# Low part of the rotary key: one full-width GpSimd subtraction, with the half-row layout built afterwards on VectorE

A Trainium2 kernel in raw Bass, reviewed for correctness before it was run.

## The reference

~~~python
import math
import jax, jax.numpy as jnp
from jax import lax
import numpy as np
D_MODEL = 1024
BATCH = 1
SEQ = 512
DEPTH = 2
DEC_BATCH = 1
DEC_SEQ = 64
PAST_LEN = 128
CHUNK = 64
Q_BLOCK = 128
DSA_Q_BLOCK = 32
NORM_EPS = 1e-6
SUBLN_EPS = 1e-5
N_EVEN = (DEPTH + 1) // 2
N_ODD = DEPTH // 2
MLA_HEADS = 8
MLA_NOPE = 128
MLA_ROPE = 64
MLA_V = 128
Q_LORA = 384
KV_LORA = 256
ROPE_THETA = 10000.0
MLA_SCALE = (MLA_NOPE + MLA_ROPE) ** -0.5
DIFF_HEADS = 8
DIFF_DIM = 64
DIFF_SCALE = DIFF_DIM ** -0.5
DIFF_QK = DIFF_HEADS * 2 * DIFF_DIM
DSA_HEADS = 8
DSA_DIM = 128
DSA_W = DSA_HEADS * DSA_DIM
DSA_SCALE = DSA_DIM ** -0.5
IDX_HEADS = 8
IDX_DIM = 64
IDX_SCALE = IDX_DIM ** -0.5 * IDX_HEADS ** -0.5
DSA_TOPK = 256
NUM_BUCKETS = 32
MAX_DISTANCE = 128
REL_HEADS = 8
D_FF = -(-8 * D_MODEL // (3 * 256)) * 256
IN_EVEN = Q_LORA + KV_LORA + MLA_ROPE + 3 * DIFF_QK
SPLIT_EVEN = [Q_LORA, Q_LORA + KV_LORA, Q_LORA + KV_LORA + MLA_ROPE,
              Q_LORA + KV_LORA + MLA_ROPE + DIFF_QK, Q_LORA + KV_LORA + MLA_ROPE + 2 * DIFF_QK]
MIX_EVEN = MLA_HEADS * MLA_V + DIFF_HEADS * 2 * DIFF_DIM
IN_ODD = 3 * DSA_W + IDX_HEADS * IDX_DIM + IDX_DIM + IDX_HEADS
SPLIT_ODD = [DSA_W, 2 * DSA_W, 3 * DSA_W, 3 * DSA_W + IDX_HEADS * IDX_DIM,
             3 * DSA_W + IDX_HEADS * IDX_DIM + IDX_DIM]
kernel_name = 'hybrid_mla_diff_dsa_streaming_step'
def _rmsnorm(x, g, eps=NORM_EPS):
    xf = x.astype(jnp.float32)
    y = xf * lax.rsqrt(jnp.mean(xf * xf, axis=-1, keepdims=True) + eps)
    return (y * g.astype(jnp.float32)).astype(x.dtype)
def _rope(x, pos):
    half = x.shape[-1] // 2
    inv = ROPE_THETA ** (-jnp.arange(half, dtype=jnp.float32) / half)
    ang = pos.astype(jnp.float32)[:, None] * inv[None, :]
    ang = ang.reshape((pos.shape[0],) + (1,) * (x.ndim - 3) + (half,))
    cos, sin = jnp.cos(ang), jnp.sin(ang)
    x1 = x[..., :half].astype(jnp.float32)
    x2 = x[..., half:].astype(jnp.float32)
    return jnp.concatenate([x1 * cos - x2 * sin, x2 * cos + x1 * sin], axis=-1).astype(x.dtype)
def _chunk_mask(q_pos, k_pos):
    return (k_pos[None, :] // CHUNK) <= (q_pos[:, None] // CHUNK)
def _t5_bucket(rel):
    nb = NUM_BUCKETS // 2
    max_exact = nb // 2
    ret = jnp.where(rel > 0, nb, 0)
    n = jnp.abs(rel)
    nf = jnp.maximum(n, 1).astype(jnp.float32)
    large = max_exact + (jnp.log(nf / max_exact) / math.log(MAX_DISTANCE / max_exact)
                         * (nb - max_exact)).astype(jnp.int32)
    large = jnp.minimum(large, nb - 1)
    return ret + jnp.where(n < max_exact, n, large)
def _rel_bias(rel, table):
    return table[_t5_bucket(rel)].astype(jnp.float32)
def _sweep(attend, q_pos, q_args, block):
    s = q_pos.shape[0]
    if s <= block or s % block:
        return attend(q_pos, *q_args)
    def one(i):
        start = i * block
        qp = lax.dynamic_slice_in_dim(q_pos, start, block)
        qs = [lax.dynamic_slice_in_dim(a, start, block, axis=1) for a in q_args]
        return attend(qp, *qs)
    out = jnp.moveaxis(lax.map(one, jnp.arange(s // block)), 0, 1)
    return out.reshape((out.shape[0], s) + out.shape[3:])
def _mla_attend(q_pos, q_nope, q_pe, k_nope, k_pe, v, k_pos):
    logits = (jnp.einsum('bqhd,bkhd->bhqk', q_nope, k_nope)
              + jnp.einsum('bqhr,bkr->bhqk', q_pe, k_pe)).astype(jnp.float32) * MLA_SCALE
    logits = jnp.where(_chunk_mask(q_pos, k_pos), logits, -jnp.inf)
    p = jax.nn.softmax(logits, axis=-1).astype(v.dtype)
    return jnp.einsum('bhqk,bkhd->bqhd', p, v)
def _diff_attend(q_pos, q, k, v, k_pos, rel_table, lam):
    k2 = k.reshape(k.shape[:3] + (2, DIFF_DIM))
    bias = jnp.moveaxis(_rel_bias(k_pos[None, :] - q_pos[:, None], rel_table), -1, 0)
    logits = jnp.einsum('bqhmd,bkhmd->bmhqk', q, k2).astype(jnp.float32) * DIFF_SCALE + bias
    logits = jnp.where(_chunk_mask(q_pos, k_pos), logits, -jnp.inf)
    p = jax.nn.softmax(logits, axis=-1)
    attn = (p[:, 0] - lam * p[:, 1]).astype(v.dtype)
    return jnp.einsum('bhqk,bkhd->bqhd', attn, v)
def _dsa_attend(q_pos, q, q_idx, w_idx, k, v, k_idx, k_pos, rel_table, top_k):
    dots = jnp.einsum('bqhd,bkd->bqhk', q_idx, k_idx)
    score = jnp.einsum('bqh,bqhk->bqk', w_idx, jax.nn.relu(dots)).astype(jnp.float32) * IDX_SCALE
    score = jnp.where(_chunk_mask(q_pos, k_pos), score, -jnp.inf)
    top_val, top_idx = lax.top_k(score, top_k)
    valid = top_val > -jnp.inf
    gather = jax.vmap(lambda rows, idx: rows[idx])
    k_sel = gather(k, top_idx)
    v_sel = gather(v, top_idx)
    rel = k_pos[top_idx] - q_pos[None, :, None]
    bias = jnp.moveaxis(_rel_bias(rel, rel_table), -1, 1)
    logits = jnp.einsum('bqhd,bqkhd->bhqk', q, k_sel).astype(jnp.float32) * DSA_SCALE + bias
    logits = jnp.where(valid[:, None], logits, -jnp.inf)
    p = jax.nn.softmax(logits, axis=-1).astype(v.dtype)
    return jnp.einsum('bhqk,bqkhd->bqhd', p, v_sel)
def _even_mixer(h, pos, past, w_in, g_q_lora, w_q_up, g_kv_lora, w_kv_up,
                lam_q1, lam_k1, lam_q2, lam_k2, g_subln, w_out, rel_table, lam_init):
    b, s, _ = h.shape
    q_lat, kv_lat, kpe_raw, dq, dk, dv = jnp.split(h @ w_in, SPLIT_EVEN, axis=-1)
    q = (_rmsnorm(q_lat, g_q_lora) @ w_q_up).reshape(b, s, MLA_HEADS, MLA_NOPE + MLA_ROPE)
    q_nope, q_pe = q[..., :MLA_NOPE], _rope(q[..., MLA_NOPE:], pos)
    ckv = _rmsnorm(kv_lat, g_kv_lora)
    kpe = _rope(kpe_raw, pos)
    dq = dq.reshape(b, s, DIFF_HEADS, 2, DIFF_DIM)
    dk = dk.reshape(b, s, DIFF_HEADS, 2 * DIFF_DIM)
    dv = dv.reshape(b, s, DIFF_HEADS, 2 * DIFF_DIM)
    new = (ckv, kpe, dk, dv)
    if past is None:
        ckv_all, kpe_all, dk_all, dv_all = new
    else:
        ckv_all, kpe_all, dk_all, dv_all = [jnp.concatenate([c, n], axis=1) for c, n in zip(past, new)]
    n_keys = ckv_all.shape[1]
    k_pos = jnp.arange(n_keys, dtype=jnp.int32)
    kv = (ckv_all @ w_kv_up).reshape(b, n_keys, MLA_HEADS, MLA_NOPE + MLA_V)
    k_nope, v_mla = kv[..., :MLA_NOPE], kv[..., MLA_NOPE:]
    a_out = _sweep(lambda qp, qn, qr: _mla_attend(qp, qn, qr, k_nope, kpe_all, v_mla, k_pos),
                   pos, (q_nope, q_pe), Q_BLOCK)
    lam = (jnp.exp(jnp.sum(lam_q1.astype(jnp.float32) * lam_k1.astype(jnp.float32)))
           - jnp.exp(jnp.sum(lam_q2.astype(jnp.float32) * lam_k2.astype(jnp.float32))) + lam_init)
    b_out = _sweep(lambda qp, qd: _diff_attend(qp, qd, dk_all, dv_all, k_pos, rel_table, lam),
                   pos, (dq,), Q_BLOCK)
    b_out = _rmsnorm(b_out, g_subln, SUBLN_EPS) * (1.0 - lam_init)
    mixed = jnp.concatenate([a_out.reshape(b, s, -1), b_out.reshape(b, s, -1)], axis=-1)
    return mixed @ w_out, new
def _odd_mixer(h, pos, past, w_in, w_out, rel_table):
    b, s, _ = h.shape
    q, k, v, q_idx, k_idx, w_idx = jnp.split(h @ w_in, SPLIT_ODD, axis=-1)
    q = q.reshape(b, s, DSA_HEADS, DSA_DIM)
    k = k.reshape(b, s, DSA_HEADS, DSA_DIM)
    v = v.reshape(b, s, DSA_HEADS, DSA_DIM)
    q_idx = q_idx.reshape(b, s, IDX_HEADS, IDX_DIM)
    new = (k, v, k_idx)
    if past is None:
        k_all, v_all, kidx_all = new
    else:
        k_all, v_all, kidx_all = [jnp.concatenate([c, n], axis=1) for c, n in zip(past, new)]
    n_keys = k_all.shape[1]
    k_pos = jnp.arange(n_keys, dtype=jnp.int32)
    top_k = min(DSA_TOPK, n_keys // 4)
    out = _sweep(lambda qp, qq, qi, wi: _dsa_attend(qp, qq, qi, wi, k_all, v_all, kidx_all, k_pos,
                                                     rel_table, top_k),
                 pos, (q, q_idx, w_idx), DSA_Q_BLOCK)
    return out.reshape(b, s, -1) @ w_out, new
def _swiglu(h, w_gate, w_up, w_down):
    return (jax.nn.silu(h @ w_gate) * (h @ w_up)) @ w_down
def setup_inputs(seed: int = 0) -> dict:
    key = jax.random.key(seed)
    ks = iter(jax.random.split(key, 40))
    def nrm(shape, scale):
        return jax.random.normal(next(ks), shape, jnp.float32) * scale
    def gain(shape):
        return 1.0 + 0.02 * jax.random.normal(next(ks), shape, jnp.float32)
    return {
        'x_prompt': nrm((BATCH, SEQ, D_MODEL), 1.0),
        'x_sample': nrm((DEC_BATCH, DEC_SEQ, D_MODEL), 1.0),
        'cache_mla_ckv': nrm((N_EVEN, DEC_BATCH, PAST_LEN, KV_LORA), 1.0),
        'cache_mla_kpe': nrm((N_EVEN, DEC_BATCH, PAST_LEN, MLA_ROPE), 1.0),
        'cache_diff_k': nrm((N_EVEN, DEC_BATCH, PAST_LEN, DIFF_HEADS, 2 * DIFF_DIM), 1.0),
        'cache_diff_v': nrm((N_EVEN, DEC_BATCH, PAST_LEN, DIFF_HEADS, 2 * DIFF_DIM), 1.0),
        'cache_dsa_k': nrm((N_ODD, DEC_BATCH, PAST_LEN, DSA_HEADS, DSA_DIM), 1.0),
        'cache_dsa_v': nrm((N_ODD, DEC_BATCH, PAST_LEN, DSA_HEADS, DSA_DIM), 1.0),
        'cache_dsa_kidx': nrm((N_ODD, DEC_BATCH, PAST_LEN, IDX_DIM), 1.0),
        'g_attn_even': gain((N_EVEN, D_MODEL)),
        'w_in_even': nrm((N_EVEN, D_MODEL, IN_EVEN), D_MODEL ** -0.5),
        'g_q_lora': gain((N_EVEN, Q_LORA)),
        'w_q_up': nrm((N_EVEN, Q_LORA, MLA_HEADS * (MLA_NOPE + MLA_ROPE)), Q_LORA ** -0.5),
        'g_kv_lora': gain((N_EVEN, KV_LORA)),
        'w_kv_up': nrm((N_EVEN, KV_LORA, MLA_HEADS * (MLA_NOPE + MLA_V)), KV_LORA ** -0.5),
        'lambda_q1': nrm((N_EVEN, DIFF_DIM), 0.1),
        'lambda_k1': nrm((N_EVEN, DIFF_DIM), 0.1),
        'lambda_q2': nrm((N_EVEN, DIFF_DIM), 0.1),
        'lambda_k2': nrm((N_EVEN, DIFF_DIM), 0.1),
        'g_diff_subln': gain((N_EVEN, 2 * DIFF_DIM)),
        'w_out_even': nrm((N_EVEN, MIX_EVEN, D_MODEL), MIX_EVEN ** -0.5),
        'g_attn_odd': gain((N_ODD, D_MODEL)),
        'w_in_odd': nrm((N_ODD, D_MODEL, IN_ODD), D_MODEL ** -0.5),
        'w_out_odd': nrm((N_ODD, DSA_W, D_MODEL), DSA_W ** -0.5),
        'rel_bias_table': nrm((NUM_BUCKETS, REL_HEADS), 0.2),
        'g_ffn': gain((DEPTH, D_MODEL)),
        'w_gate': nrm((DEPTH, D_MODEL, D_FF), D_MODEL ** -0.5),
        'w_up': nrm((DEPTH, D_MODEL, D_FF), D_MODEL ** -0.5),
        'w_down': nrm((DEPTH, D_FF, D_MODEL), D_FF ** -0.5),
        'g_final': gain((D_MODEL,)),
    }
def reference(x_prompt, x_sample, cache_mla_ckv, cache_mla_kpe, cache_diff_k, cache_diff_v,
              cache_dsa_k, cache_dsa_v, cache_dsa_kidx, g_attn_even, w_in_even, g_q_lora, w_q_up,
              g_kv_lora, w_kv_up, lambda_q1, lambda_k1, lambda_q2, lambda_k2, g_diff_subln,
              w_out_even, g_attn_odd, w_in_odd, w_out_odd, rel_bias_table, g_ffn, w_gate, w_up,
              w_down, g_final):
    xp, xs = x_prompt, x_sample
    past_len = cache_mla_ckv.shape[2]
    pos_p = jnp.arange(xp.shape[1], dtype=jnp.int32)
    pos_s = past_len + jnp.arange(xs.shape[1], dtype=jnp.int32)
    even_p, even_s, odd_p, odd_s = [], [], [], []
    for layer in range(DEPTH):
        if layer % 2 == 0:
            e = layer // 2
            lam_init = 0.8 - 0.6 * math.exp(-0.3 * layer)
            args = (w_in_even[e], g_q_lora[e], w_q_up[e], g_kv_lora[e], w_kv_up[e],
                    lambda_q1[e], lambda_k1[e], lambda_q2[e], lambda_k2[e], g_diff_subln[e],
                    w_out_even[e], rel_bias_table, lam_init)
            dp, st_p = _even_mixer(_rmsnorm(xp, g_attn_even[e]), pos_p, None, *args)
            past = (cache_mla_ckv[e], cache_mla_kpe[e], cache_diff_k[e], cache_diff_v[e])
            ds, st_s = _even_mixer(_rmsnorm(xs, g_attn_even[e]), pos_s, past, *args)
            even_p.append(st_p)
            even_s.append(st_s)
        else:
            o = layer // 2
            args = (w_in_odd[o], w_out_odd[o], rel_bias_table)
            dp, st_p = _odd_mixer(_rmsnorm(xp, g_attn_odd[o]), pos_p, None, *args)
            past = (cache_dsa_k[o], cache_dsa_v[o], cache_dsa_kidx[o])
            ds, st_s = _odd_mixer(_rmsnorm(xs, g_attn_odd[o]), pos_s, past, *args)
            odd_p.append(st_p)
            odd_s.append(st_s)
        xp = xp + dp
        xs = xs + ds
        xp = xp + _swiglu(_rmsnorm(xp, g_ffn[layer]), w_gate[layer], w_up[layer], w_down[layer])
        xs = xs + _swiglu(_rmsnorm(xs, g_ffn[layer]), w_gate[layer], w_up[layer], w_down[layer])
    y_prompt = _rmsnorm(xp, g_final)
    y_sample = _rmsnorm(xs, g_final)
    mla_ckv_p, mla_kpe_p, diff_k_p, diff_v_p = [jnp.stack(a) for a in zip(*even_p)]
    mla_ckv_s, mla_kpe_s, diff_k_s, diff_v_s = [jnp.stack(a) for a in zip(*even_s)]
    dsa_k_p, dsa_v_p, dsa_kidx_p = [jnp.stack(a) for a in zip(*odd_p)]
    dsa_k_s, dsa_v_s, dsa_kidx_s = [jnp.stack(a) for a in zip(*odd_s)]
    return (y_prompt, y_sample,
            mla_ckv_p, mla_kpe_p, diff_k_p, diff_v_p, dsa_k_p, dsa_v_p, dsa_kidx_p,
            mla_ckv_s, mla_kpe_s, diff_k_s, diff_v_s, dsa_k_s, dsa_v_s, dsa_kidx_s)
_drawn_inputs = setup_inputs
def setup_inputs(seed=0):
    import zlib
    import numpy as np
    out = dict(_drawn_inputs(seed))
    spreads = {}
    factors = {'g_q_lora': 4.784,
     'g_kv_lora': 2.686,
     'g_final': 25.021,
     'lambda_k1': 2.836,
     'lambda_k2': 3.714,
     'g_diff_subln': 5.082,
     'g_attn_odd': 2.702,
     'g_ffn': 3.305,
     'cache_dsa_v': 2.737}
    for name, (base, spread) in spreads.items():
        noise = np.random.default_rng([zlib.crc32(name.encode()), seed]).standard_normal(out[name].shape)
        drawn = base * np.exp(spread * noise) if base else spread * noise
        out[name] = __import__('jax').numpy.asarray(drawn.astype(out[name].dtype))
    for name, factor in factors.items():
        out[name] = (out[name] * factor).astype(out[name].dtype)
    return out
~~~

## The kernel before

This version failed with a data race:

~~~text
RaceCondition: Serialization hazard (Pool instruction with Q7 core 4 reading SBUF partitions 64-79 then Pool instruction with Q7 core 0 reading SBUF partitions 64-79): the earlier instruction is Pool instruction #39 and engine Pool is only synchronized with Pool instructions through #24 when the current instruction issues; two Q7 cores both reading, or both writing, the same 16 SBUF partitions at the same time can corrupt data and hang the Pool engine (seen on trn2 hardware). Make the Pool engine wait for the earlier instruction's completion before it issues the current one.
Earlier instruction:
I-16710 :  PL TensorTensor wait:S[job_hi]>=5 out=[dt.float32r@CKl_114_set+704:[[1408, 128], [1, 576]]] in=[dt.float32@YL_132_set+2304:[[2880, 128], [1, 576]], dt.float32@CKh_113_set+704:[[1408, 128], [1, 576]]] op=AluOpType.subtract  update:S[job_lo]++1
Current instruction:
I-16713 :  PL TensorTensor out=[dt.float32r@KPLO_108_set+45056:[[704, 64], [1, 576]]] in=[dt.float32@BO_87_set+73728:[[1152, 64], [1, 576]], dt.float32@KPEh_106_set+45056:[[704, 64], [1, 576]]] op=AluOpType.subtract  update:S[job_lo]++1
~~~

Parts that the change does not touch are left out, as marked.

~~~python
import math
from contextlib import ExitStack
import numpy as np
import concourse.bass as bass
from concourse import mybir
F32 = mybir.dt.float32
F32R = mybir.dt.float32r
BF16 = mybir.dt.bfloat16
ALU = mybir.AluOpType
ACT = mybir.ActivationFunctionType
P = 128
D = 1024
DT = D // P
SEQ, DEC, PAST = 512, 64, 128
CHUNK = 64
NT = SEQ + DEC
HALF = NT // 2
NK = NT + PAST
KHALF = NK // 2
QT = SEQ // P
TOK_TILES = QT + 1
NORM_EPS, SUBLN_EPS = 1e-6, 1e-5
HEADS = 8
HD = 128
Q_LORA, KV_LORA, ROPE = 384, 256, 64
QLT, KLT = Q_LORA // P, KV_LORA // P
MLA_SCALE = (HD + ROPE) ** -0.5
DIFF_DIM = 64
DIFF_SCALE = DIFF_DIM ** -0.5
DSA_SCALE = HD ** -0.5
IDX_DIM = 64
IDX_SCALE = IDX_DIM ** -0.5 * HEADS ** -0.5
LAM_INIT = 0.8 - 0.6 * math.exp(-0.3 * 0)
BUCKETS, MAX_DISTANCE = 32, 128
TOPK_PROMPT = min(256, SEQ // 4)
TOPK_SAMPLE = min(256, (PAST + DEC) // 4)
D_FF = 2816
FT = D_FF // P
PARTS = (12, 10)
EVEN_LAT = Q_LORA + KV_LORA + ROPE
ODD_IDX = 3 * HEADS * HD
UNIT = 8 * P
SLOTS_ATTENTION, SLOTS_FFN = 3, 4
AHEAD = 2
BIG = -1.0e30
TAKEN = -3.0e38
BIAS_W = SEQ + DEC + PAST
REL = SEQ + P
# ... lines 49 to 61 left out
LAYER_HEADS = (range(0, 16), range(16, 24))
ALL_HEADS = range(24)
# ... lines 64 to 78 left out
CHUNKS = {
# ... lines 80 to 82 left out
SLOTS = 8
# ... lines 84 to 88 left out
def build(nc, a, outs, scratch):
# ... lines 90 to 112 left out
    BIAS_AFTER = {i + 1: (2 * i, 2 * i + 1) for i in range(HEADS // 2)}
# ... lines 114 to 135 left out
    def plan_attention(h):
# ... lines 137 to 139 left out
        LONG, SHORT = 0, 1
# ... lines 141 to 247 left out
    IDX_TILES = (1, 2, 3, 4)
    EARLY_TILES, LATE_TILES = IDX_TILES[:2], IDX_TILES[2:]
    ROUNDS = max(TOPK_PROMPT, TOPK_SAMPLE) // 8
    LATE_ROUNDS = (8, 11, 14, ROUNDS)
# ... lines 252 to 297 left out
    with ctx:
# ... lines 299 to 315 left out
        X = sb("X", [P, DT, NT])
        XGh, XGl = sb("XGh", [P, DT, NT], F32R), sb("XGl", [P, DT, NT], F32R)
        RAW = [sb(f"RAW{i}", [P, UNIT]) for i in range(SLOTS_ATTENTION)]
        WH = [sb(f"WH{i}", [P, UNIT], F32R) for i in range(SLOTS_ATTENTION)]
        WL = [sb(f"WL{i}", [P, UNIT], F32R) for i in range(SLOTS_ATTENTION)]
# ... lines 321 to 325 left out
        RSTD = sb("RSTD", [P, NT])
        sq_off = cursor[0]
        SQ, SACC = sb("SQ", [P, NT]), sb("SACC", [P, NT])
        IDN, ONES = sb("IDN", [P, P]), sb("ONES", [P, P])
        IDB = sb("IDB", [P, P], BF16)
        MROW, MONE = sb("MROW", [P, P], BF16), sb("MONE", [P, CHUNK], BF16)
        NG = 5 * DT + QLT + KLT + 1
        GV = sb("GV", [P, NG])
        GSUB = sb("GSUB", [P, 1])
        LAM = sb("LAM", [P, 4])
        NLAM = sb("NLAM", [P, 1])
        STAT = sb("STAT", [P, 2, 16])
        SEED = sb("SEED", [P, 1])
        shared = cursor[0]
        RSTDQ = sb("RSTDQ", [P, NT])
# ... lines 341 to 347 left out
        BO = sb("BO", [P, 2, NT])
# ... lines 349 to 351 left out
        PR, SX = (PR0, PR1), (SX0, SX1)
# ... lines 353 to 355 left out
        YQ, YK, YV = sb("YQ", [P, NT]), sb("YK", [P, NK]), sb("YV", [P, NK])
# ... lines 357 to 360 left out
        VF = sb("VF", [P, TOK_TILES + 1, HD])
        keys_off = cursor[0]
        KF, KC = sb("KF", [P, TOK_TILES, HD]), sb("KC", [P, HD])
# ... lines 364 to 367 left out
        KPL = (KPLE, KPLO)
        (MH0, MH1), end2 = overlay(extras, ("MH0", [P, BIAS_W], F32), ("MH1", [P, BIAS_W], F32))
        MH = (MH0, MH1)
# ... lines 371 to 375 left out
        QP = (QPE, QPO)
# ... lines 377 to 407 left out
        def pb(name, cols):
            return ctx.enter_context(nc.psum_tensor(name, [P, cols], F32))
        ACC = [pb("ACC0", 1024), pb("ACC1", 1024)]
        S = [pb("S0", 512), pb("S1", 512)]
        T = [pb("T0", 512), pb("T1", 512)]
        def sem(name):
            return ctx.enter_context(nc.semaphore(name))
# ... lines 415 to 441 left out
        STAGE = (YK, YV)
# ... lines 443 to 489 left out
        GOFF = {0: 0, 1: DT, 2: 2 * DT, 3: 3 * DT, 4: 4 * DT}
        GQ, GKV, GS = 5 * DT, 5 * DT + QLT, 5 * DT + QLT + KLT
        XFIN = DT
        block = ctx.enter_context(nc.Block())
        @block.sync
        def _(sp):
# ... lines 496 to 530 left out
            def load_unit(*name):
# ... lines 532 to 534 left out
                if name[0] == "pe":
                    wq = a["w_q_up"][0]
                    half = ROPE // 2
                    for k in range(QLT):
# ... lines 539 to 542 left out
                        sp.dma_start(dst, pe).then_inc(loaded, 16)
                        sp.dma_start(dsw[:, :, 0:half], pe[:, :, half:ROPE]).then_inc(loaded, 16)
                        sp.dma_start(dsw[:, :, half:ROPE], pe[:, :, 0:half]).then_inc(loaded, 16)
                    return
                for off, n, src in unit_loads(name):
# ... lines 548 to 572 left out
            for o in (0, ROPE):
                sp.dma_start(CCK[:, KV_LORA + o:KV_LORA + o + ROPE], a["cache_mla_kpe"][0, 0]).then_inc(cc_in, 16)
            def prologue(g):
                if kind_of(g) == "mla":
# ... lines 577 to 581 left out
            def store_keys(g):
                sp.wait_ge(t_free, tr.made("v5", g))
                dst = ("diff_k", "dsa_k")[kind_of(g) == "dsa"]
                c = slice((g % HEADS) * HD, (g % HEADS + 1) * HD)
# ... lines 586 to 657 left out
        FREE = 2
# ... lines 659 to 661 left out
                body(i)
            if peel:
                body(DT // 2 - 1, True)
        def used_halves(layer, part):
            return DT * (len(PARTS) * layer + part)
        exps, exp_before, last_exp = Order(), {}, {}
        for h in ALL_HEADS:
            for t in range(TOK_TILES):
                for m in range(maps(h)):
                    exps.add(h, t, m)
                    exp_before[h, t, m] = last_exp.get(m)
                    last_exp[m] = exps.made(h, t, m)
        def job_of(name):
            w = name[0]
            if w == "qg":
                i = name[1]
                return YL[:, i, :], QGh[:, i, :], QGl[:, i, :]
            if w == "ckv":
                i = name[1]
                return YL[:, QLT + i, :], CKh[:, i, 0:NT], CKl[:, i, 0:NT]
            if w == "kpe":
                return BO[:, 0, :], KPEh[:, 0:NT], None
            if w == "qi":
                i = name[1]
                return BO[:, i % 2, :], QIh[:, i, :], QIl[:, i, :]
            g = name[1]
            if w == "q":
                return YQ[:, :], Qh[g % 2][:, :], Ql[g % 2][:, :]
            if w == "k":
                n = NK if kind_of(g) == "mla" else NT
                return YK[:, 0:n], Kh[:, 0:n], Kl[:, 0:n]
            if w == "v":
                return VF[:, :, :], Vh[:, :, :], Vl[:, :, :]
            if w == "o":
                return BO[:, g % 2, :], MIXh[:, g % 2, :], MIXl[:, g % 2, :]
        def job_source(name):
            w = name[0]
            if w in ("qg", "ckv"):
                return lat_ready, jobs.made(*name)
            if w == "kpe":
                return lat_ready, jobs.made(*name)
            if w == "qi":
                return acc_free, acc.made(*name)
# ... lines 705 to 737 left out
        def _(pe):
# ... lines 739 to 759 left out
                    pe.wait_ge(s_free, last_s(23 if i == 3 else 15))
                    pe.wait_ge(sum_read, i)
                pe.wait_ge(sacc, XFIN * i + XFIN)
                for b in range(2):
                    ins = pe.matmul(S[b][:, 0:HALF], ONES[:, :], SACC[:, b * HALF:(b + 1) * HALF], start=True, stop=True)
                ins.then_inc(sum_done, 1)
            def project_x(name, wname, k0, k1, norm, m=P, stride=P):
                out = open_pair(*name) if k0 == 0 else pair(acc.at(*name))
                wh, wl = unit_ready(*wname)
                for k in range(k0, k1):
                    if norm is not None:
                        pe.wait_ge(xg_lo, XFIN * norm + k + 1)
                    ins = k_tile(out, wh, wl, k * stride, m, XGh[:, k, :], XGl[:, k, :], k == 0, k == DT - 1)
                if k1 == DT:
                    ins.then_inc(acc_done, 1)
            def rotate_to_tokens(name):
                n = tr.at(*name)
                if n >= 2:
                    pe.wait_ge(t_free, n - 1)
                return T[n % 2]
            pe.wait_ge(c_in, 16 * 9)
            pe.wait_ge(setup_c, 8)
            out = open_pair("gv")
            pe.transpose(out[0:P, 0:NG], GR[0:NG, :], IDN[0:NG, 0:NG]).then_inc(acc_done, 1)
            for m in range(DT):
                pe.wait_ge(x_in[2 * m // DT], 32)
                out = open_pair("x", m)
                for t in range(QT):
                    pe.transpose(out[:, t * P:(t + 1) * P], XT[:, t, m * P:(m + 1) * P], IDN[:, :])
                pe.transpose(out[:, SEQ:NT], XT[0:DEC, QT, m * P:(m + 1) * P], IDN[0:DEC, 0:DEC]).then_inc(acc_done, 1)
            pe.wait_ge(b_in, 16 * 3)
            out = open_pair("vrow")
            pe.matmul(out[0:HEADS, 0:SEQ], TAB[:, :], OH[:, 0:SEQ], start=True, stop=True)
            pe.matmul(out[0:HEADS, SEQ:REL], TAB[:, :], OH[:, SEQ:REL], start=True, stop=True).then_inc(acc_done, 1)
            for i in range(QLT + KLT):
                project_x(("lat", i), ("lat", i), 0, DT, 0)
                if i == 0:
                    norm_sum(0)
                for h in BIAS_AFTER.get(i, ()):
                    pe.wait_ge(v_ld, 16)
                    out = open_pair("bias", h)
                    pe.matmul(out[:, 0:SEQ], JREV[:, :], NSK[:, h, :], start=True, stop=True).then_inc(acc_done, 1)
            project_x(("kp",), ("kp",), 0, DT, 0)
# ... lines 803 to 814 left out
            def latents_to_tokens():
                pe.wait_ge(job_hi, jobs.made("kpe"))
                for t in range(TOK_TILES):
                    out = rotate_to_tokens(("lat", t))
# ... lines 819 to 821 left out
                    pe.transpose(out[0:r, KLT * P:KLT * P + ROPE], BO[0:ROPE, 0, t * P:t * P + r],
                                 IDN[0:ROPE, 0:ROPE]).then_inc(t_done, 1)
            def latent_product(name, wname, first_col, stride, k0, k1, total, xh, xl, width):
                out = open_pair(*name) if k0 == 0 else pair(acc.at(*name))
# ... lines 826 to 848 left out
            def values_to_tokens(h):
# ... lines 850 to 856 left out
                if kind_of(h) == "mla":
                    pe.transpose(out[:, P:2 * P], YV[:, NT:NK], IDN[:, :]).then_inc(t_done, 1)
                else:
                    pe.transpose(out[0:DEC, P:2 * P], YK[:, SEQ:NT], IDN[:, :]).then_inc(t_done, 1)
            def head_scores(h, t):
                kind, r, w = kind_of(h), rows_of(t), keys_of(t)
                qh, ql = Qh[h % 2], Ql[h % 2]
                if t == 0:
                    pe.wait_ge(job_lo, jobs.made("k", h))
                    if kind == "mla":
                        pe.wait_ge(pe_lo, h // 2 + 1)
                    else:
                        pe.wait_ge(t_free, tr.made("kc", h))
                qc, kc = q_cols(t), k_cols(t)
                if kind == "diff":
# ... lines 872 to 922 left out
            def weighted_values(h):
                out = open_pair("pv", h)
                pe.wait_ge(t_free, tr.made("p", h, QT))
                pe.wait_ge(job_lo, jobs.made("v", h))
                for j in range(QT):
                    for part, (v, p) in enumerate(((Vh, PTh), (Vh, PTl), (Vl, PTh))):
# ... lines 929 to 939 left out
            def output_tile(p, m):
                out = open_pair("wo", p, m)
                wh, wl = unit_ready("wo", p, m // 4)
                if m == 0:
                    pe.wait_ge(job_lo, jobs.made("o", p + 1))
                for k in range(2):
                    ins = k_tile(out, wh, wl, k * 4 * P + (m % 4) * P, P, MIXh[:, k, :], MIXl[:, k, :], k == 0, k == 1)
# ... lines 947 to 1011 left out
            def prologue(g):
                if kind_of(g) == "mla":
                    pe.wait_ge(job_lo, jobs.made("qg", QLT - 1))
                    prepare(g, "pe", 0, QLT)
                    prepare(g, "ps", 0, QLT)
                    prepare(g, "q", 0, QLT)
                    latents_to_tokens()
                    pe.wait_ge(job_lo, jobs.made("ckv", KLT - 1))
                    pe.wait_ge(t_free, tr.made("cc"))
                    prepare(g, "k", 0, KLT)
                    prepare(g, "v", 0, KLT)
# ... lines 1023 to 1039 left out
            for t in range(TOK_TILES):
                out = rotate_to_tokens(("ki", t))
                r, n = rows_of(t), IDX_DIM + HEADS
                pe.transpose(out[0:r, 0:n], YK[0:n, t * P:t * P + r], IDN[0:n, 0:n]).then_inc(t_done, 1)
            pe.wait_ge(job_lo, jobs.made("qi", 3))
            pe.wait_ge(kidx_lo, 2)
            pe.wait_ge(t_free, tr.made("kic"))
            pe.wait_ge(sum_read, 3)
            for t in IDX_TILES:
# ... lines 1049 to 1065 left out
            def turn_result(t, c):
# ... lines 1067 to 1069 left out
                else:
                    pe.wait_ge(t_free, n - 1)
                for i in range(4):
                    m = 4 * c + i
# ... lines 1074 to 1089 left out
        def _(act):
# ... lines 1091 to 1101 left out
            def rotated_hi(g):
# ... lines 1103 to 1105 left out
                act.activation(QPE[0:ROPE, :], YQ[0:ROPE, :], ACT.Copy)
                act.activation(QPO[ROPE:P, :], YQ[ROPE:P, :], ACT.Copy).then_inc(pe_hi, 1)
            def job(*name):
                src, hi, _ = job_of(name)
# ... lines 1110 to 1160 left out
            job("kpe")
            act.wait_ge(t_done, tr.made("cc"))
            out = T[tr.at("cc") % 2]
            act.activation(CKh[:, :, NT:NK], out[:, 0:KLT * P].rearrange("p (i c) -> p i c", i=KLT), ACT.Copy)
            act.activation(KPEh[:, NT:NK], out[:, KLT * P:(KLT + 1) * P], ACT.Copy).then_inc(pt_hi, 1)
            def cached_keys_hi(g):
                act.wait_ge(t_done, tr.made("kc", g))
                if g:
                    act.wait_ge(s_done, last_s(g - 1))
                act.activation(Kh[:, NT:NK], T[tr.at("kc", g) % 2][:, 0:P], ACT.Copy).then_inc(pt_hi, 1)
            def exponents(h, t):
                kind, r, w = kind_of(h), rows_of(t), keys_of(t)
# ... lines 1173 to 1196 left out
            def b_square(h):
                act.wait_ge(acc_free, acc.made("pv", h))
                if h > 8:
                    act.wait_ge(acc_done, acc.made("bs", h - 1))
                act.activation(SQ[:, :], BO[:, h % 2, :], ACT.Square).then_inc(b_sq, 1)
            def b_root(p):
                act.wait_ge(rb_recip, p - 8 + 2)
# ... lines 1204 to 1307 left out
            act.wait_ge(t_done, tr.made("kic"))
            act.activation(KIh[:, NT:NK], T[tr.at("kic") % 2][:, 0:P], ACT.Copy).then_inc(pt_hi, 1)
            act.wait_ge(t_free, tr.made("ki", QT))
            act.dma_start(outs["dsa_kidx_prompt"].rearrange("(t p) d -> p t d", p=P), KIF[:, 0:QT, 0:IDX_DIM]).then_inc(kif_out, 16)
            act.dma_start(outs["dsa_kidx_sample"], KIF[0:DEC, QT, 0:IDX_DIM]).then_inc(kif_out, 16)
# ... lines 1313 to 1351 left out
        def _(dve):
            steps = [0]
            def link(ins):
                steps[0] += 1
                ins.then_inc(chain, 1)
                dve.wait_ge(chain, steps[0])
            def unit_lo(name):
# ... lines 1359 to 1364 left out
                dve.tensor_tensor(WL[slot][:, 0:n], RAW[slot][:, 0:n], WH[slot][:, 0:n].bitcast(F32),
                                  ALU.subtract).then_inc(w_lo, 1)
            def begin(*place):
                for name in splits[place]:
# ... lines 1369 to 1376 left out
            def x_lo(m, norm):
                gcol = GOFF[norm] + m
                dve.wait_ge(xg_hi, XFIN * norm + m + 1)
                dve.scalar_tensor_tensor(out=XGl[:, m, :], in0=X[:, m, :], scalar=GV[:, gcol:gcol + 1],
                                         in1=XGh[:, m, :].bitcast(F32), op0=ALU.mult, op1=ALU.subtract).then_inc(xg_lo, 1)
            def rstd(i):
                dve.wait_ge(sum_done, i + 1)
# ... lines 1384 to 1412 left out
            dve.wait_ge(lam_exp, 1)
            dve.tensor_scalar(NLAM[:, :], LAM[:, 3:4], LAM[:, 2:3], -LAM_INIT, ALU.subtract, ALU.add).then_inc(setup_d, 1)
            def bias_tile(h):
                st, out = STAGE[h % 2], pair(acc.at("bias", h))
# ... lines 1417 to 1437 left out
            dve.tensor_tensor(two(YK[:, 0:NT]), halves(pair(acc.at("ks"))), two(SIN[:, :]), ALU.mult).then_inc(acc_free, 1)
            for n, (name, width, dst) in enumerate(((("qsum",), Q_LORA, RSTDQ), (("ksum",), KV_LORA, SQ))):
                dve.wait_ge(acc_done, acc.made(*name))
                dve.tensor_scalar(two(dst[:, :]), halves(pair(acc.at(*name))), 1.0 / width, NORM_EPS,
                                  ALU.mult, ALU.add).then_inc(acc_free, 1)
            for i in range(QLT):
                dve.tensor_scalar(YL[:, i, :], YL[:, i, :], GV[:, GQ + i:GQ + i + 1], None, ALU.mult).then_inc(lat_ready, 1)
            dve.wait_ge(lat_root, 2)
            link(dve.reciprocal(SQ[:, :], SQ[:, :]))
            for i in range(KLT):
                dve.scalar_tensor_tensor(out=YL[:, QLT + i, :], in0=YL[:, QLT + i, :], scalar=GV[:, GKV + i:GKV + i + 1],
                                         in1=SQ[:, :], op0=ALU.mult, op1=ALU.mult).then_inc(lat_ready, 1)
            link(dve.tensor_tensor(YQ[:, :], YQ[:, :], YK[:, 0:NT], ALU.add))
            dve.tensor_tensor(BO[:, 0, :], YQ[:, :], RSTD[:, :], ALU.mult).then_inc(lat_ready, 1)
            link(dve.reciprocal(RSTDQ[:, :], RSTDQ[:, :]))
            link(dve.tensor_tensor(COS[:, :], COS[:, :], RSTDQ[:, :], ALU.mult))
            link(dve.tensor_tensor(SIN[:, :], SIN[:, :], RSTDQ[:, :], ALU.mult))
            out = T[tr.at("cc") % 2]
            dve.wait_ge(pt_hi, turned.made("cc"))
            dve.tensor_tensor(CKl[:, :, NT:NK], out[:, 0:KLT * P].rearrange("p (i c) -> p i c", i=KLT),
                              CKh[:, :, NT:NK].bitcast(F32), ALU.subtract)
            for m, low in ((0, KPLE), (1, KPLO)):
                rows = slice(ROPE * m, ROPE * (m + 1))
                ins = dve.tensor_tensor(low[rows, NT:NK], out[rows, KLT * P:(KLT + 1) * P], KPEh[rows, NT:NK].bitcast(F32),
                                        ALU.subtract)
            ins.then_inc(t_free, 1)
            def take_latents():
                for t in range(TOK_TILES):
                    r = rows_of(t)
                    dve.wait_ge(t_done, tr.made("lat", t))
                    dve.tensor_copy(CKF[0:r, t, :], T[tr.at("lat", t) % 2][0:r, 0:KV_LORA + ROPE]).then_inc(t_free, 1)
            def write_projection(g, what):
                kind = kind_of(g)
                out = pair(acc.at(what, g))
                dve.wait_ge(acc_done, acc.made(what, g))
                if what in ("pe", "ps"):
                    dve.wait_ge(job_lo, jobs.made({"pe": "q", "ps": "k"}[what], g) if g else jobs.made("kpe"))
                if what in ("q", "k"):
                    before = last_split((what, "kpe"), what, g)
                    if before:
                        dve.wait_ge(job_lo, before)
                if kind == "mla":
                    if what == "q":
                        ins = dve.tensor_tensor(two(YQ[:, :]), halves(out), two(RSTDQ[:, :]), ALU.mult)
                    elif what == "pe":
                        ins = dve.tensor_tensor(two(YQ[:, :]), halves(out), two(COS[:, :]), ALU.mult)
                    elif what == "ps":
# ... lines 1485 to 1495 left out
            def rotated_lo(g):
                dve.wait_ge(pe_hi, g // 2 + 1)
                dve.tensor_tensor(QPE[ROPE:P, :], YQ[0:ROPE, :], QPE[0:ROPE, :].bitcast(F32), ALU.subtract)
                dve.tensor_tensor(QPO[0:ROPE, :], YQ[ROPE:P, :], QPO[ROPE:P, :].bitcast(F32),
                                  ALU.subtract).then_inc(pe_lo, 1)
            def last_split(kinds, *name):
                found = [n for n in jobs.names[:jobs.at(*name)] if n[0] in kinds]
                return jobs.made(*found[-1]) if found else None
            def cached_keys_lo(g):
                dve.wait_ge(pt_hi, turned.made("kc", g))
                dve.tensor_tensor(Kl[:, NT:NK], T[tr.at("kc", g) % 2][:, 0:P], Kh[:, NT:NK].bitcast(F32),
                                  ALU.subtract).then_inc(t_free, 1)
            def take_keys(g):
                dve.wait_ge(t_done, tr.made("k", g))
                if g > 8:
                    dve.wait_ge(kf_out, 16 * 2 * stored_before(g))
                dve.tensor_copy(KF[:, 0:QT, :], T[tr.at("k", g) % 2][:, :].rearrange("p (t d) -> p t d", t=QT)).then_inc(t_free, 1)
            def stored_before(g):
                return g - 8
            def take_values(h):
                dve.wait_ge(t_done, tr.made("v", h))
                if h:
                    dve.wait_ge(job_lo, jobs.made("v", h - 1))
                if h > 8:
                    dve.wait_ge(vf_out, 16 * 2 * stored_before(h))
                dve.tensor_copy(VF[:, 0:QT, :], T[tr.at("v", h) % 2][:, :].rearrange("p (t d) -> p t d", t=QT)).then_inc(t_free, 1)
                out = T[tr.at("v5", h) % 2]
                dve.wait_ge(t_done, tr.made("v5", h))
                dve.tensor_copy(VF[0:DEC, QT, :], out[0:DEC, 0:P])
                if kind_of(h) == "mla":
                    dve.tensor_copy(VF[:, TOK_TILES, :], out[:, P:2 * P]).then_inc(t_free, 1)
                else:
                    dve.tensor_copy(KF[0:DEC, QT, :], out[0:DEC, P:2 * P]).then_inc(t_free, 1)
            def row_maxima(h, t):
                kind, r, w, n = kind_of(h), rows_of(t), keys_of(t), step_of(h, t)
# ... lines 1531 to 1565 left out
            def turned_lo(h, t):
                out = T[tr.at("p", h, t) % 2]
                dve.wait_ge(pt_hi, turned.made("p", h, t))
                if t < QT:
                    dve.tensor_tensor(PTl[:, 0:t + 1, t * P:(t + 1) * P], out[:, 0:(t + 1) * P].rearrange("p (j q) -> p j q", q=P),
                                      PTh[:, 0:t + 1, t * P:(t + 1) * P].bitcast(F32), ALU.subtract).then_inc(t_free, 1)
                else:
                    dve.tensor_tensor(PSl[0:DEC, 0, :], out[0:DEC, 0:DEC], PSh[0:DEC, 0, :].bitcast(F32), ALU.subtract)
                    dve.tensor_tensor(PSl[:, 1, :], out[:, DEC:2 * DEC], PSh[:, 1, :].bitcast(F32), ALU.subtract).then_inc(t_free, 1)
            def take_output(h):
                dve.wait_ge(acc_done, acc.made("pv", h))
                if h % 16 >= 2:
                    dve.wait_ge(job_lo, jobs.made("o", h - 2))
                dve.tensor_copy(BO[:, h % 2, :], pair(acc.at("pv", h))[:, 0:NT]).then_inc(acc_free, 1)
            def b_mean(h):
                dve.wait_ge(acc_done, acc.made("bs", h))
# ... lines 1582 to 1666 left out
            def ffn(layer):
                norm = 2 * layer + 2
                rstd(2 * layer + 1)
                for part, n in enumerate(PARTS):
# ... lines 1671 to 1673 left out
                    with dve.Fori(0, n // 2) as i:
                        for j in range(4):
# ... lines 1676 to 1678 left out
                            dve.tensor_tensor(WL[slot][:, :], RAW[slot][:, :], WH[slot][:, :].bitcast(F32),
                                              ALU.subtract).then_inc(w_lo, 1)
                            dve.wait_ge(acc_done, a0 + j + 1 + 4 * i)
                            if j % 2 == 0:
# ... lines 1683 to 1687 left out
                    def down(i, is_last=False):
                        for j in range(4):
# ... lines 1690 to 1692 left out
                            else:
# ... lines 1694 to 1696 left out
                                dve.tensor_tensor(WL[slot][:, 0:c], RAW[slot][:, 0:c], WH[slot][:, 0:c].bitcast(F32),
                                                  ALU.subtract).then_inc(w_lo, 1)
                            if j % 2:
                                q = j // 2
# ... lines 1701 to 1703 left out
                                dve.tensor_tensor(x, halves(pair(da + q)), x, ALU.add).then_inc(acc_free, 1)
                                if part == 1 and norm == 4:
                                    dve.wait_ge(acc_free, da + q + 1 + 2 * i)
                                    dve.tensor_scalar(
                                        YX[:, bass.ds(m, 1), :].rearrange("p a n -> p (a n)"),
                                        X[:, bass.ds(m, 1), :].rearrange("p a n -> p (a n)"),
                                        GV[:, bass.ds(m + GOFF[4], 1)], None, ALU.mult).then_inc(y_done, 1)
                                if part == 1 and norm < 4:
                                    dve.wait_ge(xg_hi, XFIN * norm + q + 1 + 2 * i)
                                    dve.scalar_tensor_tensor(
                                        out=XGl[:, bass.ds(m, 1), :].rearrange("p a n -> p (a n)"),
                                        in0=X[:, bass.ds(m, 1), :].rearrange("p a n -> p (a n)"),
                                        scalar=GV[:, bass.ds(m + GOFF[norm], 1)],
                                        in1=XGh[:, bass.ds(m, 1), :].rearrange("p a n -> p (a n)").bitcast(F32),
                                        op0=ALU.mult, op1=ALU.subtract).then_inc(xg_lo, 1)
                    loop_down(dve, down, layer, part)
            def prologue(g):
                begin("pe", g)
                write_projection(g, "pe")
                write_projection(g, "ps")
                begin("q", g)
                rotated_lo(g)
                write_projection(g, "q")
                take_latents()
                begin("kv", g)
                write_projection(g, "k")
                write_projection(g, "v")
            prologue(0)
            for h in LAYER_HEADS[0]:
                attention(h)
            tail(15, 1)
            ffn(0)
            rstd(2)
            for i in range(4):
                begin("qi", i)
                if i >= 2:
                    dve.wait_ge(job_lo, jobs.made("qi", i - 2))
                evacuate(("qi", i), times(BO[:, i % 2, :], RSTD))
            begin("ki")
            n = IDX_DIM + HEADS
            dve.wait_ge(acc_done, acc.made("ki"))
            dve.tensor_tensor(YK[0:n, 0:NT].rearrange("p (b c) -> p b c", b=2), halves(pair(acc.at("ki")))[0:n],
                              two(RSTD[0:n, :]), ALU.mult).then_inc(acc_free, 1)
            dve.wait_ge(kidx_hi, 2)
            dve.tensor_tensor(KIl[0:IDX_DIM, 0:NT], YK[0:IDX_DIM, 0:NT], KIh[0:IDX_DIM, 0:NT].bitcast(F32),
                              ALU.subtract).then_inc(kidx_lo, 1)
            dve.wait_ge(kidx_lo, 1)
            dve.tensor_copy(KIl[IDX_DIM:2 * IDX_DIM, 0:NT], KIl[0:IDX_DIM, 0:NT].bitcast(F32)).then_inc(kidx_lo, 1)
            dve.wait_ge(pt_hi, turned.made("kic"))
            dve.tensor_tensor(KIl[:, NT:NK], T[tr.at("kic") % 2][:, 0:P], KIh[:, NT:NK].bitcast(F32), ALU.subtract).then_inc(t_free, 1)
            for t in range(TOK_TILES):
                r = rows_of(t)
                dve.wait_ge(t_done, tr.made("ki", t))
                dve.tensor_copy(KIF[0:r, t, :], T[tr.at("ki", t) % 2][0:r, 0:n]).then_inc(t_free, 1)
            dve.wait_ge(t_free, tr.made("ki", QT))
            link(dve.tensor_scalar(WIDX[:, 0:QT, :], KIF[:, 0:QT, IDX_DIM:n], IDX_SCALE, None, ALU.mult))
            link(dve.tensor_scalar(WIDX[0:DEC, QT, :], KIF[0:DEC, QT, IDX_DIM:n], IDX_SCALE, None, ALU.mult))
# ... lines 1761 to 1806 left out
        def _(pool):
            def begin(*place):
                for name in splits[place]:
                    if by_pool(name):
                        slot, n = slot_of[name], unit_cols[name]
                        pool.wait_ge(w_hi, units.made(*name))
                        pool.tensor_tensor(WL[slot][:, 0:n], RAW[slot][:, 0:n], WH[slot][:, 0:n].bitcast(F32),
                                           ALU.subtract).then_inc(w_lo_pool, 1)
            def job(*name):
                src, hi, lo = job_of(name)
                pool.wait_ge(job_hi, jobs.made(*name))
                pool.tensor_tensor(lo, src, hi.bitcast(F32), ALU.subtract).then_inc(job_lo, 1)
            def add_squares(norm):
                for m in range(DT):
                    n = XFIN * norm + m
                    pool.wait_ge(sq_done, n + 1)
                    if m == 0:
                        pool.tensor_copy(SACC[:, :], squares_of(norm, m)).then_inc(sacc, 1)
                    else:
                        pool.wait_ge(sacc, n)
                        pool.tensor_tensor(SACC[:, :], SACC[:, :], squares_of(norm, m), ALU.add).then_inc(sacc, 1)
            pool.memset(ONES[:, :], 1.0).then_inc(setup_c, 1)
            pool.memset(MROW[:, 0:CHUNK], BIG).then_inc(setup_c, 1)
            pool.memset(MROW[:, CHUNK:P], 0.0).then_inc(setup_c, 1)
            for low in KPL:
                pool.memset(low[:, :].bitcast(F32), 0.0).then_inc(setup_c, 1)
            pool.memset(MONE[:, :], 1.0).then_inc(setup_c, 1)
            pool.memset(STAT[:, :, :], 0.0).then_inc(setup_c, 1)
            pool.memset(VF[:, :, :], 0.0).then_inc(setup_c, 1)
            for s in (sg_done, h_out, h_lo):
                pool.memset(SEED[:, :], 0.0).then_inc(s, FREE)
                pool.wait_ge(s, FREE)
            add_squares(0)
            for h in range(HEADS):
                pool.wait_ge(bias_made, h + 1)
                pool.dma_start(scratch["bias"][h], STAGE[h % 2][:, :]).then_inc(bias_st[h % 2], 16)
            begin("kp")
            begin("ks")
            for i in range(QLT):
                job("qg", i)
            for i in range(KLT):
                job("ckv", i)
            pool.wait_ge(job_hi, jobs.made("kpe"))
            for m, low in enumerate(KPL):
                rows = slice(ROPE * m, ROPE * (m + 1))
                ins = pool.tensor_tensor(low[rows, 0:NT], BO[rows, 0, :], KPEh[rows, 0:NT].bitcast(F32), ALU.subtract)
            ins.then_inc(job_lo, 1)
            def load_bias(h):
                if h in (8, 9):
                    pool.wait_ge(s_done, last_s(7))
                    for stored in bias_st:
                        pool.wait_ge(stored, 16 * HEADS // 2)
                else:
                    pool.wait_ge(s_free, last_s(h - 2))
                pool.dma_start(MH[h % 2][:, :], scratch["bias"][h % HEADS]).then_inc(bias_in[h % 2], 16)
            def load_cached_keys(g):
                if g > 8:
                    pool.wait_ge(t_done, tr.made("kc", g - 1))
                else:
                    pool.wait_ge(s_done, last_s(g - 1))
                src = a["cache_diff_k"] if kind_of(g) == "diff" else a["cache_dsa_k"]
                pool.dma_start(KC[:, :], src[0, 0, :, g % HEADS, :]).then_inc(kc_in, 16)
            def load_cached_values(g):
                pool.wait_ge(job_lo, jobs.made("v", g - 1))
                src = a["cache_diff_v"] if kind_of(g) == "diff" else a["cache_dsa_v"]
                pool.dma_start(VF[:, TOK_TILES, :], src[0, 0, :, g % HEADS, :]).then_inc(vc_in, 16)
            def rope(g):
                pool.wait_ge(acc_free, acc.made("ps", g))
# ... lines 1875 to 1910 left out
            def ffn(layer):
                for part, n in enumerate(PARTS):
                    h0 = hidden_made(layer, part) - n
                    with pool.Fori(0, n // 2) as i:
                        for q in range(2):
# ... lines 1916 to 1920 left out
                            pool.tensor_tensor(HHl[:, bass.ds(2 * i + q, 1), :].rearrange("p a n -> p (a n)"), HF[:, q, :],
                                               HHh[:, bass.ds(2 * i + q, 1), :].rearrange("p a n -> p (a n)").bitcast(F32),
                                               ALU.subtract).then_inc(h_lo, 1)
                norm = 2 * layer + 2
                pool.wait_ge(sacc, XFIN * norm)
# ... lines 1926 to 1929 left out
            job("q", 0)
            pool.wait_ge(t_free, tr.made("lat", QT))
            for name, c0, c1 in (("mla_ckv", 0, KV_LORA), ("mla_kpe", KV_LORA, KV_LORA + ROPE)):
                pool.dma_start(outs[name + "_prompt"].rearrange("(t p) d -> p t d", p=P), CKF[:, 0:QT, c0:c1]).then_inc(lat_out, 16)
# ... lines 1934 to 1972 left out
_INS = ["x_prompt", "x_sample", "cache_mla_ckv", "cache_mla_kpe", "cache_diff_k", "cache_diff_v", "cache_dsa_k",
# ... lines 1974 to 1976 left out
_TOKEN_OUTS = [("mla_ckv", 256, (256,)), ("mla_kpe", 64, (64,)), ("diff_k", 1024, (8, 128)), ("diff_v", 1024, (8, 128)),
               ("dsa_k", 1024, (8, 128)), ("dsa_v", 1024, (8, 128)), ("dsa_kidx", 64, (64,))]
def _constants():
# ... lines 1980 to 1992 left out
    return {"eye": np.eye(P, dtype=f), "flip": np.ascontiguousarray(np.eye(P, dtype=f)[::-1]), "onehot": onehot,
            "cos": np.tile(cos, (4, 1)), "sin": np.tile(np.concatenate([-sin, sin]), (2, 1))}
def kernel(**inputs):
# ... lines 1996 to 2000 left out
    for name, v in given.items():
        arrays[f"in_{name}_dram"] = v
        args[name] = nc.dram_tensor(f"in_{name}_dram", v.shape, mybir.dt.from_np(v.dtype), kind="ExternalInput").ap()
    rows = {"prompt": SEQ, "sample": DEC}
    for group, n in rows.items():
        for name, cols, _ in [("y", D, None)] + _TOKEN_OUTS:
            key = f"{name}_{group}"
            outs[key] = nc.dram_tensor(f"out_{key}_dram", (n, cols), F32, kind="ExternalOutput").ap()
    scratch = {"vrow": nc.dram_tensor("bias_row", (HEADS, REL), F32, kind="Internal").ap(),
               "bias": nc.dram_tensor("bias_tiles", (HEADS, P, BIAS_W), F32, kind="Internal").ap()}
# ... lines 2011 to 2018 left out
~~~

## The change

The low-order remainder of the rotary key is needed in two zero-padded layouts: `KPLE` holds it in rows 0–63 and `KPLO` in rows 64–127. The change has GpSimd compute the remainder once over all 128 partitions into `KPLE` through the ordinary `job("kpe")` path, and VectorE does the same for the cached columns. In `prologue(0)` VectorE then copies the upper rows into `KPLO` and clears them in `KPLE`. Every Pool split therefore starts at partition 0, and the setup count drops by the one memset that is no longer needed.

~~~diff
--- before.py
+++ after.py
@@ -679,9 +679,9 @@
             if w == "ckv":
                 i = name[1]
                 return YL[:, QLT + i, :], CKh[:, i, 0:NT], CKl[:, i, 0:NT]
             if w == "kpe":
-                return BO[:, 0, :], KPEh[:, 0:NT], None
+                return BO[:, 0, :], KPEh[:, 0:NT], KPLE[:, 0:NT]
             if w == "qi":
                 i = name[1]
                 return BO[:, i % 2, :], QIh[:, i, :], QIl[:, i, :]
             g = name[1]
@@ -777,9 +777,9 @@
                 if n >= 2:
                     pe.wait_ge(t_free, n - 1)
                 return T[n % 2]
             pe.wait_ge(c_in, 16 * 9)
-            pe.wait_ge(setup_c, 8)
+            pe.wait_ge(setup_c, 7)
             out = open_pair("gv")
             pe.transpose(out[0:P, 0:NG], GR[0:NG, :], IDN[0:NG, 0:NG]).then_inc(acc_done, 1)
             for m in range(DT):
                 pe.wait_ge(x_in[2 * m // DT], 32)
@@ -1455,13 +1455,10 @@
             out = T[tr.at("cc") % 2]
             dve.wait_ge(pt_hi, turned.made("cc"))
             dve.tensor_tensor(CKl[:, :, NT:NK], out[:, 0:KLT * P].rearrange("p (i c) -> p i c", i=KLT),
                               CKh[:, :, NT:NK].bitcast(F32), ALU.subtract)
-            for m, low in ((0, KPLE), (1, KPLO)):
-                rows = slice(ROPE * m, ROPE * (m + 1))
-                ins = dve.tensor_tensor(low[rows, NT:NK], out[rows, KLT * P:(KLT + 1) * P], KPEh[rows, NT:NK].bitcast(F32),
-                                        ALU.subtract)
-            ins.then_inc(t_free, 1)
+            dve.tensor_tensor(KPLE[:, NT:NK], out[:, KLT * P:(KLT + 1) * P], KPEh[:, NT:NK].bitcast(F32),
+                              ALU.subtract).then_inc(t_free, 1)
             def take_latents():
                 for t in range(TOK_TILES):
                     r = rows_of(t)
                     dve.wait_ge(t_done, tr.made("lat", t))
@@ -1721,8 +1718,12 @@
                 begin("pe", g)
                 write_projection(g, "pe")
                 write_projection(g, "ps")
                 begin("q", g)
+                dve.wait_ge(job_lo, jobs.made("kpe"))
+                dve.wait_ge(t_free, tr.made("cc"))
+                link(dve.tensor_copy(KPLO[ROPE:P, :], KPLE[ROPE:P, :].bitcast(F32)))
+                dve.memset(KPLE[ROPE:P, :].bitcast(F32), 0.0)
                 rotated_lo(g)
                 write_projection(g, "q")
                 take_latents()
                 begin("kv", g)
@@ -1827,10 +1828,9 @@
                         pool.tensor_tensor(SACC[:, :], SACC[:, :], squares_of(norm, m), ALU.add).then_inc(sacc, 1)
             pool.memset(ONES[:, :], 1.0).then_inc(setup_c, 1)
             pool.memset(MROW[:, 0:CHUNK], BIG).then_inc(setup_c, 1)
             pool.memset(MROW[:, CHUNK:P], 0.0).then_inc(setup_c, 1)
-            for low in KPL:
-                pool.memset(low[:, :].bitcast(F32), 0.0).then_inc(setup_c, 1)
+            pool.memset(KPLO[:, :].bitcast(F32), 0.0).then_inc(setup_c, 1)
             pool.memset(MONE[:, :], 1.0).then_inc(setup_c, 1)
             pool.memset(STAT[:, :, :], 0.0).then_inc(setup_c, 1)
             pool.memset(VF[:, :, :], 0.0).then_inc(setup_c, 1)
             for s in (sg_done, h_out, h_lo):
@@ -1845,13 +1845,9 @@
             for i in range(QLT):
                 job("qg", i)
             for i in range(KLT):
                 job("ckv", i)
-            pool.wait_ge(job_hi, jobs.made("kpe"))
-            for m, low in enumerate(KPL):
-                rows = slice(ROPE * m, ROPE * (m + 1))
-                ins = pool.tensor_tensor(low[rows, 0:NT], BO[rows, 0, :], KPEh[rows, 0:NT].bitcast(F32), ALU.subtract)
-            ins.then_inc(job_lo, 1)
+            job("kpe")
             def load_bias(h):
                 if h in (8, 9):
                     pool.wait_ge(s_done, last_s(7))
                     for stored in bias_st:
~~~

## The check

The check is the build for the chip, then a run in the instruction-level simulator with its race detector on. The run must end, and the outputs must be finite and agree with the reference within bounds. The ways it can end:

A. it passes
B. a data race: two accesses to the same memory (SBUF, PSUM or DRAM) that nothing orders, a PSUM bank conflict among them
C. a semaphore race: a wait that different increments can meet, or an increment or clear that is not ordered with a wait and can change what the wait sees
D. deadlock or hang: instructions wait on each other for ever, whether the build finds the cycle, the simulator stops, or the run times out
E. NaN or inf turns up in an output or on the way
F. wrong values: finite, but they differ from the reference by more than the check allows
G. a read of memory that was never written or still holds another tile's data, or an access out of bounds
H. the build refuses the kernel: no space, an operand or instruction that the hardware rules do not allow, or a check of the builder such as low-precision accumulation
I. the chip stops the program with an error

## The review, before the run

**The reported hazard.** The old second Pool subtraction started at partition 64, so core 0 read partitions 64–79 while core 4 could still be reading them for `job("ckv", 1)`. The new operands are `BO[:, 0, :], KPEh[:, 0:NT], KPLE[:, 0:NT]`, all 128 rows from partition 0. Each core stays on its own 16 partitions, so consecutive Pool splits no longer cross. The memsets shown also start at partition 0. The rest of the Pool `rope` body and the Pool attention code are not shown, and a half-row operand there would raise the same error.

**`KPLE`: initialisation and writers.** It no longer gets a memset.
- Columns 0–575 come from the Pool job on all rows.
- Columns 576–703 come from `dve.tensor_tensor(KPLE[:, NT:NK], ...)` on all rows.
- These are disjoint bytes that cover all 704 columns before the copy reads them.
- The PSUM source `out[:, KLT * P:(KLT + 1) * P]` is 128 wide. Its 128 rows are filled because the cached rotary key is loaded twice, `for o in (0, ROPE)`.
- `KPEh[:, NT:NK]` is ordered by the `pt_hi` wait.

**Copy and clear.**
- `dve.wait_ge(job_lo, jobs.made("kpe"))` orders the copy after Pool's write.
- `dve.wait_ge(t_free, tr.made("cc"))` orders it after VectorE's own cached-column write. The Trainium skill's VectorE page says same-engine program order does not make a read-after-write safe, so this wait is needed, and it is present.
- `link(...)` waits for the copy before `dve.memset(KPLE[ROPE:P, :]...)` destroys its source.

**`KPLO`.** Pool clears all of it at setup, and VectorE later overwrites rows 64–127. The awaited `job_lo` belongs to a later Pool instruction, and VectorE has also waited on PE work that follows the `setup_c` wait. Rows 0–63 stay zero, as the odd-head layout requires.

**PE reads.** `head_scores` waits `pe_lo >= h // 2 + 1`. That increment sits on the last operation of `rotated_lo(0)`, which VectorE issues after the copy and the memset. The memset has no increment of its own and relies on in-order VectorE completion. `QPE` already relies on this, because only the `QPO` subtraction increments.

**Counts.**
- `setup_c`: `ONES` 1, `MROW` 2, `KPLO` 1, `MONE` 1, `STAT` 1, `VF` 1, total 7, against `pe.wait_ge(setup_c, 7)`. A leftover wait for 8 in omitted code would hang; none is visible.
- `job_lo` still rises once for `kpe`.
- `t_free` still rises once for `cc`.
- `link` counts through `steps`, so later targets shift with it.

**Deadlock.** `write_projection(0, "pe")` already waits for the same `job_lo` value. The `cc` increment is earlier in VectorE's own stream. Neither new wait depends on later VectorE work. `prologue` on VectorE is called only for `g = 0`, so the clear cannot repeat and wipe valid data.

**Reuse of `BO`.** Pool reads `BO[:, 0, :]`. VectorE has passed the `kpe` wait long before `take_output(0)` overwrites it.

**Legality and numerics.** Copying F32R data through `.bitcast(F32)` into an F32R tile matches the existing `KIl` copy. The bitcast memset to zero was already used on this tile. Rounding an already rounded remainder again changes nothing. The copy has one SBUF input, so the rule on two inputs in different quadrants does not apply. The products are unchanged: the packed query's high half meets the remainder and its low half meets zero.

**Least trusted place.** The earlier run stopped near the start of Pool's stream, so that run exercised nothing after it. The omitted Pool code and the `QPE`/`QPO` reuse across head pairs deserve the least trust. The edited lines themselves are closed by the waits quoted above.

Chances: A 0.73, B 0.11, C 0.02, D 0.04, E 0.01, F 0.04, G 0.02, H 0.02, I 0.01.

Forecast: A

## The result

The version failed with a data race.

~~~text
RaceCondition: Single-core race (core 0)
WRITE(YQ_92) without proper synchronization with prior op READ(YQ_92) which is DVE instruction #86, but this WRITE is only synchronized with DVE instructions through #84.
Prior Instruction I-13233 : DVE TensorTensor wait:S[pe_hi]>=1 out=[dt.float32r@QPE_115_set+36864:[[576, 64], [1, 576]]] in=[dt.float32@YQ_92_set:[[576, 64], [1, 576]], dt.float32@QPE_115_set:[[576, 64], [1, 576]]] op=AluOpType.subtract 
Current Instruction I-13237 : DVE TensorTensor wait:S[job_lo]>=6 out=[dt.float32@YQ_92_set:[[576, 128], [1, 576]]] in=[dt.float32@ACC1_set:[[1024, 128], [512, 2], [1, 288]], dt.float32@RSTDQ_78_set:[[576, 128], [1, 576]]] op=AluOpType.mult  update:S[acc_free]++1
~~~

## The repair

A later version passed the same check. Against the failing version:

~~~diff
--- before.py
+++ after.py
@@ -1467,18 +1467,20 @@
                 kind = kind_of(g)
                 out = pair(acc.at(what, g))
                 dve.wait_ge(acc_done, acc.made(what, g))
                 if what in ("pe", "ps"):
                     dve.wait_ge(job_lo, jobs.made({"pe": "q", "ps": "k"}[what], g) if g else jobs.made("kpe"))
                 if what in ("q", "k"):
                     before = last_split((what, "kpe"), what, g)
                     if before:
                         dve.wait_ge(job_lo, before)
+                if what == "q" and g <= HEADS:
+                    dve.wait_ge(pe_lo, max(1, (g + 1) // 2))
                 if kind == "mla":
                     if what == "q":
                         ins = dve.tensor_tensor(two(YQ[:, :]), halves(out), two(RSTDQ[:, :]), ALU.mult)
                     elif what == "pe":
                         ins = dve.tensor_tensor(two(YQ[:, :]), halves(out), two(COS[:, :]), ALU.mult)
                     elif what == "ps":
                         ins = dve.tensor_tensor(two(YK[:, 0:NT]), halves(out), two(SIN[:, :]), ALU.mult)
                     else:
                         ins = dve.tensor_copy(two((YK, YV)[what == "v"][:, :], KHALF), khalves(out))
~~~

## Why

The fault is a write-after-read on `YQ` inside VectorE's own stream. It sits in lines that the change did not touch.

In VectorE's `prologue(0)`, `rotated_lo(g)` comes directly before `write_projection(g, "q")`. `rotated_lo(0)` waits for `pe_hi`, then issues two subtractions. The first reads `YQ[0:ROPE, :]` into `QPE[ROPE:P, :]` and carries no increment. The second reads `YQ[ROPE:P, :]` into `QPO[0:ROPE, :]` and carries `.then_inc(pe_lo, 1)`.

`write_projection(0, "q")` then overwrites all 128 rows: `ins = dve.tensor_tensor(two(YQ[:, :]), halves(out), two(RSTDQ[:, :]), ALU.mult)`. Its waits are `dve.wait_ge(acc_done, acc.made(what, g))` and `dve.wait_ge(job_lo, before)`.
- The first is raised by PE.
- The second is raised by Pool. Three `qg`, two `ckv` and one `kpe` give 6, which is the `S[job_lo]>=6` in the message.

Neither follows from the two subtractions. The value 6 is the `kpe` split, which VectorE had already awaited before `rotated_lo`. No printed VectorE wait before the write is on `pe_lo`, the only semaphore that the two subtractions raise.

The message's numbers agree. The prior read waits for `S[pe_hi]>=1`, which is `g // 2 + 1` at g = 0. Its operands are the first subtraction's, and it is VectorE instruction #86. VectorE's last known completion is #84. The new code puts a linked `tensor_copy` and an unlinked `memset` just before `rotated_lo`, so by this count #84 is the copy and #85 the memset. The write follows with nothing newer awaited. The second subtraction's read is equally unordered with it; the checker names the first.

The new `KPLE`/`KPLO` lines are not the cause. They only set the last synchronised point to #84. `rotated_lo` and the `q` write were the same in the version before. That version stopped at its Pool hazard, so it probably carried this race as well; that was not run.

The repair adds `dve.wait_ge(pe_lo, max(1, (g + 1) // 2))` ahead of the `q` write. At g = 0 the expression `(g + 1) // 2` gives 0, so `max(1, ...)` makes the wait 1. That is the increment of the second subtraction in `rotated_lo(0)`. The passing run shows that the checker takes a wait for the second subtraction as covering the first as well. The increment stands earlier in VectorE's own stream, so the wait cannot deadlock. This is a true ordering and a cure, not a silencing of the check.

For later heads the order is reversed, because `write_projection` of `pe` waits for `jobs.made("q", g)` when g is above 0. The `q` write that follows `rotated_lo(2)` is therefore q(3), and the formula asks for 2 there. It asks for 3 at g = 5 and 4 at g = 7. For g = 1, 2, 4, 6 and 8 the value has already been awaited. Whether the odd heads would have raised the same error is not settled: their calls are in omitted code and no run shows them without the wait.

The passing version keeps the whole earlier change. So the single-width `job("kpe")`, the count of 7 and the copy-and-clear on VectorE are accepted by the check, and the Pool hazard is gone.

## On a chip

Probably no harm at this place: by the held-instruction model in the Trainium skill's page "VectorE: DVE Perf Modes", the `q` write is held until earlier Vector instructions finish, because its SBUF input `RSTDQ` starts in quadrant 0 while the second subtraction's first SBUF input `YQ[ROPE:P, :]` starts in quadrant 2. That page measures stale same-engine reads after writes but no write after read, and no chip run is shown, so this rests on a model alone.

## The review in hindsight

The review forecast a pass and gave the race 0.11. It went buffer by buffer through `KPLE`, `KPLO`, `BO` and the semaphores but never listed `YQ`, although `prologue`, `rotated_lo` and the waits and `q` branch of `write_projection` are all printed.

The review came closest to the fault at "The memset has no increment of its own and relies on in-order VectorE completion. `QPE` already relies on this, because only the `QPO` subtraction increments." The passing run keeps that reliance, so the sentence was not wrong. What was missed is the next question: it looked at who waits on `pe_lo` among the PE readers, and did not ask whether the next VectorE writer of `YQ` waits on it too. The review had stated that same-engine program order does not make a read-after-write safe, and asked for a wait on VectorE's own work only at `KPLE`.

Setting the `q` write's waits, `acc_done` and `job_lo` at 6, beside the last readers of `YQ` would have shown that neither depends on those reads.

It rightly saw that the earlier run had stopped early and proved nothing about later code. It then pointed that doubt at omitted Pool code and `QPE`/`QPO` reuse, and closed with "The edited lines themselves are closed by the waits quoted above", which says nothing about the unchanged lines now reached. Its account of the edited lines agrees with the repaired run.

## What to carry to other kernels

When a change removes the error that stopped a run, review the unchanged code that will now be reached as if it were new. For each scratch buffer that one engine fills, reads and refills, find the semaphore raised by the last reader on each engine and check that the next writer waits on it or on an increment that follows from it (or that an explicit drain orders the two), even when both are on the same engine. A wait on another engine's semaphore helps only if its increment cannot come before that read has finished; here `job_lo` at 6 had been met before the read was issued.
